# A change to a kernel

A Trainium2 kernel in raw Bass. Each change is traced through the code before it is run; then its result is given, and at the end why.

## The inputs

From the reference program:

~~~python
D_MODEL = 1024
BATCH = 1
SEQ = 256
DEPTH = 2
N_MIXERS = 2
N_HEADS = 16
N_KV_HEADS = 4
HEAD_DIM = D_MODEL // N_HEADS
GROUP = N_HEADS // N_KV_HEADS
QKV_DIM = (N_HEADS + 2 * N_KV_HEADS) * HEAD_DIM
WINDOW = 128
BLOCK = 128
ROPE_THETA = 10000.0
CONV_WIDTH = 3
D_FF = 2816
N_SUBLAYERS = 3
N_ADA = 3 * N_SUBLAYERS
EPS = 1e-6
N_ATTN_LAYERS = (DEPTH + 1) // 2
N_CONV_LAYERS = DEPTH // 2
kernel_name = "hybrid_swa_sink_shortconv_macaron_adaln"
_drawn_inputs = setup_inputs
def setup_inputs(seed: int = 0) -> dict:
    key = jax.random.key(seed)
    ks = jax.random.split(key, 20)
    f32 = jnp.float32
    d = D_MODEL
    nrm = lambda k, shape, fan_in: jax.random.normal(k, shape, f32) * (fan_in ** -0.5)
    x = jax.random.normal(ks[0], (BATCH, SEQ, d), f32)
    c = jax.random.normal(ks[1], (BATCH, d), f32)
    positions = (jnp.arange(SEQ, dtype=jnp.int32)[None, :]
                 + jax.random.randint(ks[2], (BATCH, 1), 0, 4096, dtype=jnp.int32))
    norm_gain = 1.0 + 0.05 * jax.random.normal(ks[3], (DEPTH, N_SUBLAYERS, d), f32)
    w_ada = nrm(ks[4], (DEPTH, d, N_ADA * d), d)
    b_ada = 0.02 * jax.random.normal(ks[5], (DEPTH, N_ADA * d), f32)
    w_ffn_up = nrm(ks[6], (DEPTH, 2, d, 2 * D_FF), d)
    w_ffn_down = nrm(ks[7], (DEPTH, 2, D_FF, d), D_FF)
    attn_w_qkv = nrm(ks[8], (N_ATTN_LAYERS, d, QKV_DIM), d)
    attn_b_qkv = 0.02 * jax.random.normal(ks[9], (N_ATTN_LAYERS, QKV_DIM), f32)
    attn_q_gain = 1.0 + 0.05 * jax.random.normal(ks[10], (N_ATTN_LAYERS, HEAD_DIM), f32)
    attn_k_gain = 1.0 + 0.05 * jax.random.normal(ks[11], (N_ATTN_LAYERS, HEAD_DIM), f32)
    attn_sinks = 0.5 * jax.random.normal(ks[12], (N_ATTN_LAYERS, N_HEADS), f32)
    attn_w_o = nrm(ks[13], (N_ATTN_LAYERS, N_HEADS * HEAD_DIM, d), N_HEADS * HEAD_DIM)
    attn_b_o = 0.02 * jax.random.normal(ks[14], (N_ATTN_LAYERS, d), f32)
    conv_w_in = nrm(ks[15], (N_CONV_LAYERS, d, 3 * d), d)
    conv_w = nrm(ks[16], (N_CONV_LAYERS, CONV_WIDTH, d), CONV_WIDTH)
    conv_w_out = nrm(ks[17], (N_CONV_LAYERS, d, d), d)
    return {"x": x, "c": c, "positions": positions, "norm_gain": norm_gain,
            "w_ada": w_ada, "b_ada": b_ada, "w_ffn_up": w_ffn_up, "w_ffn_down": w_ffn_down,
            "attn_w_qkv": attn_w_qkv, "attn_b_qkv": attn_b_qkv, "attn_q_gain": attn_q_gain,
            "attn_k_gain": attn_k_gain, "attn_sinks": attn_sinks, "attn_w_o": attn_w_o,
            "attn_b_o": attn_b_o, "conv_w_in": conv_w_in, "conv_w": conv_w,
            "conv_w_out": conv_w_out}
def setup_inputs(seed=0):
    import zlib
    import numpy as np
    out = dict(_drawn_inputs(seed))
    spreads = {}
    factors = {'attn_b_qkv': 3.461,
     'attn_q_gain': 7.375,
     'attn_k_gain': 8.0,
     'attn_sinks': 38.248,
     'attn_b_o': 3.785}
    for name, (base, spread) in spreads.items():
        noise = np.random.default_rng([zlib.crc32(name.encode()), seed]).standard_normal(out[name].shape)
        drawn = base * np.exp(spread * noise) if base else spread * noise
        out[name] = __import__('jax').numpy.asarray(drawn.astype(out[name].dtype))
    for name, factor in factors.items():
        out[name] = (out[name] * factor).astype(out[name].dtype)
    return out
~~~

## The kernel

This version passes the check below. Parts that the changes do not touch are left out, as marked.

~~~python
from contextlib import ExitStack
import math
import numpy as np
import concourse.bass as bass
from concourse import mybir
from concourse.alu_op_type import AluOpType as ALU
F32 = mybir.dt.float32
F32R = mybir.dt.float32r
I32 = mybir.dt.int32
ACT = mybir.ActivationFunctionType
AX = mybir.AxisListType
P = 128
D = 1024
T = 256
KC = D // P
FF = 2816
NF = FF // P
HEADS, KV, HD = 16, 4, 64
GROUP = HEADS // KV
HALF = HD // 2
EPS = 1e-6
N_ADA = 9
UP = 2 * KC * P
DN = D
AW = 512
AC = AW // P
KH = KC // 2
ADA_UNITS = 2 * N_ADA * D // AW
N_ADA_START = 2 * D // AW
MASKED = -3.0e38
FFN0, ATTN, FFN1, FFN2, CONV, FFN3 = range(6)
UPS = [NF, 6, NF, NF, 12, NF]
DOWNS = [NF, KC, NF, NF, KC, NF]
U0 = [sum(UPS[:n]) for n in range(6)]
D0 = [sum(DOWNS[:n]) for n in range(6)]
N_UP, N_DOWN = sum(UPS), sum(DOWNS)
FFN_NUMBER = {FFN0: 0, FFN1: 1, FFN2: 2, FFN3: 3}
ADA_OF = {FFN0: (N_ADA_START, NF // 2)}
ADA_ATTN = N_ADA_START + NF // 2
# ... lines 40 to 42 left out
COLS = {}
# ... lines 44 to 49 left out
N_COLS = _at
S_COLS = 3 * P
def build(nc, x_t, cols_d, pos_d, bv_d, ident_d, ones_d, heads_d, mask_d, w_ada, w_up, w_down, w_qkv, w_o,
# ... lines 53 to 55 left out
    def first_row(ph):
        return FFN_NUMBER[ph] * NF if ph in FFN_NUMBER else 0
    with ExitStack() as ctx:
        def sb(name, shape, dt=F32):
            return ctx.enter_context(nc.sbuf_tensor(name, shape, dt))
        def sem(name):
            return ctx.enter_context(nc.semaphore(name))
# ... lines 63 to 68 left out
        ada_raw = sb("ada_raw", [P, 2, KH * AW])
        ada_sum = sb("ada_sum", [P, AW])
        mod = sb("mod", [P, 2 * N_ADA * KC])
        cols = sb("cols", [P, N_COLS])
        c_act = sb("c_act", [P, KC])
# ... lines 74 to 76 left out
        ones_c = sb("ones_c", [P, 1])
# ... lines 78 to 99 left out
        qk_n = sb("qk_n", [P, 2 * T])
# ... lines 101 to 121 left out
        acc = [ctx.enter_context(nc.psum_tensor(f"acc{n}", [P, 2 * T], F32)) for n in range(4)]
        pair = [ctx.enter_context(nc.psum_tensor(f"pair{n}", [P, 2 * T], F32)) for n in range(2)]
        stat = ctx.enter_context(nc.psum_tensor("stat", [P, 2 * T], F32))
        aux = ctx.enter_context(nc.psum_tensor("aux", [P, 2 * T], F32))
# ... lines 126 to 137 left out
        c_done = sem("c_done")
        ada_step = sem("ada_step")
        ada_red = sem("ada_red")
        ada_fin = sem("ada_fin")
        x_done, sq_done, mean_done, rstd_done = sem("x_done"), sem("sq_done"), sem("mean_done"), sem("rstd_done")
        ln_done, xs_done, hh_done, h_done = sem("ln_done"), sem("xs_done"), sem("hh_done"), sem("h_done")
        col_step = sem("col_step")
        gate_done, prod_done, ah_done, al_done = sem("gate_done"), sem("prod_done"), sem("ah_done"), sem("al_done")
        tab_step, tab_done = sem("tab_step"), sem("tab_done")
        biased, squared, head_mean, head_rstd, rope_step, rot_done = (sem(n) for n in (
            "biased", "squared", "head_mean", "head_rstd", "rope_step", "rot_done"))
        v_done, scored, masked, soft_step, exp_done, norm_done = (sem(n) for n in (
            "v_done", "scored", "masked", "soft_step", "exp_done", "norm_done"))
        shift_done, pt_ready, pt_done, pv_done, of_done, oh_done, ol_done = (sem(n) for n in (
            "shift_done", "pt_ready", "pt_done", "pv_done", "of_done", "oh_done", "ol_done"))
        cv_c, cv_in, cv_step, cv_pad = sem("cv_c"), sem("cv_in"), sem("cv_step"), sem("cv_pad")
        def col(name, a=0, n=None):
            lo, hi = COLS[name]
            return cols[:, lo + a:hi if n is None else lo + a + n]
        def mod_cols(layer, v):
            at = (layer * N_ADA + v) * KC
            return mod[:, at:at + KC]
        N_CONST_DMAS = 4
        start_slots = [(ada_raw[:, 0, :], ada_in[0]), (ada_raw[:, 1, :], ada_in[1]),
                       (xs[:, :, :].rearrange("p k t -> p (k t)"), start_in[0]),
                       (probs[:, :, :, :].rearrange("p a g n -> p (a g n)")[:, 0:KH * AW], start_in[1])]
        norm_of = {FFN0: (0, 0), ATTN: (0, 1), FFN1: (0, 2), FFN2: (1, 0), CONV: (1, 1), FFN3: (1, 2)}
        block = ctx.enter_context(nc.Block())
        def ada_bank(n):
            return acc[n] if isinstance(n, int) and n < N_ADA_START else aux
        @block.sync
        def _(sp):
            def load_up(ph, f, s):
                n = U0[ph] + f
                if not isinstance(n, int) or n >= 2:
                    sp.wait_ge(up_lo_done, n - 1)
                sp.dma_start(up_raw[:, s, :],
                             up_of[ph][bass.ds(first_row(ph) + f, 1), :, :].rearrange("a p n -> p (a n)")
                             ).then_inc(up_in[s], 16)
            def load_down(ph, f, s):
                n = D0[ph] + f
                if not isinstance(n, int) or n >= 2:
                    sp.wait_ge(dn_lo_done, n - 1)
                sp.dma_start(dn_raw[:, s, :],
                             down_of[ph][bass.ds(first_row(ph) + f, 1), :, :].rearrange("a p n -> p (a n)")
                             ).then_inc(dn_in[s], 16)
            def load_start(h):
                slot, landed = start_slots[h % 4]
                if h >= 4:
                    if h % 2:
                        sp.wait_ge(ada_red, (h - 4) // 2 + 1)
                    else:
                        sp.wait_ge(ada_step, 4 * (h - 4) + 2 * KH)
                sp.dma_start(slot, w_ada[h, :, :]).then_inc(landed, 16)
            sp.dma_start(cols[:, :], cols_d).then_inc(cols_in, 16)
            sp.dma_start(pos[:, :], pos_d.partition_broadcast(P)).then_inc(pos_in, 16)
            for h in range(4):
                load_start(h)
            sp.dma_start(x[:, :, :], x_t.rearrange("(k p) t -> p k t", p=P)).then_inc(x_in, 16)
            sp.dma_start(mean_w[:, :], ones_d).then_inc(mean_w_in, 16)
            for h in range(4, 2 * N_ADA_START):
                load_start(h)
            load_up(FFN0, 0, 0)
            load_up(FFN0, 1, 1)
            load_down(FFN0, 0, 0)
            sp.dma_start(bv[:, :], bv_d.partition_broadcast(P)).then_inc(consts_in, 16)
            sp.dma_start(ident[:, :], ident_d).then_inc(consts_in, 16)
            sp.dma_start(head_w[:, :], heads_d).then_inc(consts_in, 16)
            sp.dma_start(mask[:, :], mask_d).then_inc(consts_in, 16)
            def ffn_loads(ph, ups_there=False):
                if not ups_there:
                    load_up(ph, 0, 0)
                    load_up(ph, 1, 1)
                if ph != FFN0:
                    load_down(ph, 0, 0)
                with sp.Fori(1, NF // 2) as i:
                    load_up(ph, 2 * i, 0)
                    load_down(ph, 2 * i - 1, 1)
                    load_up(ph, 2 * i + 1, 1)
                    load_down(ph, 2 * i, 0)
                load_down(ph, NF - 1, 1)
            ffn_loads(FFN0, ups_there=True)
            for kind, n in (("u", 0), ("d", 0), ("u", 1), ("u", 2), ("d", 1), ("u", 3), ("d", 2), ("u", 4),
                            ("u", 5), ("d", 3), ("next", 0), ("next", 1), ("d", 4), ("d", 5), ("d", 6), ("d", 7)):
                if kind == "next":
                    load_up(FFN1, n, n)
                else:
                    (load_up if kind == "u" else load_down)(ATTN, n, n % 2)
            ffn_loads(FFN1, ups_there=True)
            ffn_loads(FFN2)
            for i in range(4):
# ... lines 229 to 236 left out
            for j in range(KC):
                sp.wait_ge(x_done, 6 * KC + j + 1 - KC)
                sp.dma_start(out_t[j * P:(j + 1) * P, :], x[:, j, :]).then_inc(stored, 16)
            sp.wait_ge(stored, 16 * KC)
        @block.scalar
        def _(act):
            def round_up(n, s):
                if isinstance(n, int) and n >= N_UP:
                    return
                act.wait_ge(up_in[s], 8 * (n - s) + 16)
                if not isinstance(n, int) or n >= 2:
                    act.wait_ge(up_done, n - 1)
                nc.scalar.activation(up_hi[:, s, :], up_raw[:, s, :], ACT.Copy).then_inc(up_hi_done, 1)
            def round_down(n, s):
                if isinstance(n, int) and n >= N_DOWN:
                    return
                act.wait_ge(dn_in[s], 8 * (n - s) + 16)
                if not isinstance(n, int) or n >= 2:
                    act.wait_ge(dn_done, n - 1)
                nc.scalar.activation(dn_hi[:, s, :], dn_raw[:, s, :], ACT.Copy).then_inc(dn_hi_done, 1)
            def load_table(function):
                nc.scalar.activation(table[:, :], col("eps"), function)
            def load_half(n, s):
                if isinstance(n, int) and n >= ADA_UNITS:
                    return
                if isinstance(n, int) and n == N_ADA_START:
                    act.wait_ge(ada_red, 3)
                else:
                    act.wait_ge(ada_step, 8 * n + 4 * s - 4)
                act.dma_start(ada_raw[:, s, :],
                              w_ada[bass.ds(2 * n + s, 1), :, :].rearrange("a p n -> p (a n)")
                              ).then_inc(ada_in[s], 16)
            def squares(ph):
                load_table(ACT.Ln)
                for j in range(KC):
                    if ph == FFN0:
                        if j == 0:
                            act.wait_ge(x_in, 16)
                    else:
                        act.wait_ge(x_done, (ph - 1) * KC + j + 1)
                    nc.scalar.activation(sq[:, j, :], x[:, j, :], ACT.Square).then_inc(sq_done, 1)
            def scale(ph):
                act.wait_ge(mean_done, ph + 1)
                nc.scalar.activation(ln_ms[:, :], stat[:, 0:T], ACT.Ln, bias=col("eps")).then_inc(ln_done, 1)
                act.wait_ge(ln_done, ph + 1)
                nc.scalar.activation(rstd[:, :], ln_ms[:, :], ACT.Exp, scale=-0.5).then_inc(rstd_done, 1)
            def shifted(ph):
                layer, sub = norm_of[ph]
                shift = mod_cols(layer, 3 * sub)
                for j in range(KC):
                    act.wait_ge(xs_done, ph * KC + j + 1)
                    nc.scalar.activation(h_hi[:, j, :], xs[:, j, :], ACT.Identity,
                                         bias=shift[:, j:j + 1]).then_inc(hh_done, 1)
                if ph in FFN_NUMBER:
                    load_table(ACT.Silu)
            def norm(ph):
                squares(ph)
                scale(ph)
                shifted(ph)
            def hidden(ph, f, s):
                g = FFN_NUMBER[ph] * NF + f
                act.wait_ge(up_done, U0[ph] + f + 1)
                nc.scalar.activation(gate_s[:, s, :], pair[s][:, 0:T], ACT.Silu).then_inc(gate_done, 1)
                if not isinstance(f, int) or f >= 2:
                    act.wait_ge(dn_done, D0[ph] + f - 1)
                act.wait_ge(prod_done, g + 1)
                nc.scalar.activation(a_hi[:, s, :], prod[:, s, :], ACT.Copy).then_inc(ah_done, 1)
            def ffn(ph):
                first, count = ADA_OF[ph]
                def period(f, s, n):
                    hidden(ph, f, s)
                    round_up(U0[ph] + f + 2, s)
                    round_down(D0[ph] + f + 1, 1 - s)
                    if n is not None:
                        load_half(n + 1, s)
                last = NF // 2 - 1
                if ph != FFN0:
                    norm(ph)
                if ph == FFN2:
                    round_down(D0[ph], 0)
                    load_half(first, 1)
                stop = min(last, count - 1) if count else last
                period(0, 0, first if count else None)
                period(1, 1, first if count else None)
                with act.Fori(1, stop) as i:
                    period(2 * i, 0, first + i if count else None)
                    period(2 * i + 1, 1, first + i if count else None)
                for i in range(stop, last):
                    period(2 * i, 0, first + i if i < count else None)
                    period(2 * i + 1, 1, first + i if i < count else None)
                period(NF - 2, 0, first + last if count > last else None)
                hidden(ph, NF - 1, 1)
                round_up(U0[ph] + NF + 1, 1)
            act.wait_ge(cols_in, 16)
            nc.scalar.activation(c_act[:, :], col("c"), ACT.Silu).then_inc(c_done, 1)
            act.wait_ge(tab_step, 8)
            for t in range(2):
# ... lines 334 to 345 left out
            def bias_square(n, b):
                act.wait_ge(up_done, U0[ATTN] + (1 if n == 0 else n + 2))
                if n >= 1:
                    act.wait_ge(rope_step, 5 * n)
                for t in range(2):
                    ins = nc.scalar.activation(qk_t[:, t * T:(t + 1) * T], pair[(0 if n == 0 else n + 1) % 2][:, t * T:(t + 1) * T],
                                               ACT.Identity, bias=b[:, t:t + 1]).then_inc(biased, 1)
                act.wait_ge(biased, 2 * n + 2)
                nc.scalar.activation(qk_sq[:, :], qk_t[:, :], ACT.Square).then_inc(squared, 1)
            def head_scale(n):
                act.wait_ge(head_mean, n + 1)
                nc.scalar.activation(qk_r[:, :], stat[:, 0:T], ACT.Ln, bias=col("eps")).then_inc(head_rstd, 1)
                act.wait_ge(head_rstd, 2 * n + 1)
                nc.scalar.activation(qk_r[:, :], qk_r[:, :], ACT.Exp, scale=-0.5).then_inc(head_rstd, 1)
            def exps(r):
                act.wait_ge(soft_step, 5 * r + 5)
                s = r % 2
                for b in range(2):
                    for g in range(KV):
                        e = probs[:, s, g, 0:P] if b == 0 else probs[:, s, g, P:S_COLS]
                        nc.scalar.activation(e, e, ACT.Exp, bias=nm_col[:, s, b * KV + g:b * KV + g + 1],
                                             accum_out=su_col[:, s, b * KV + g:b * KV + g + 1]).then_inc(exp_done, 1)
                nc.scalar.activation(es_col[:, s, :], sd_col[:, s, :], ACT.Exp).then_inc(exp_done, 1)
            def outputs(r):
                for g in range(KV):
                    n = KV * r + g
                    act.wait_ge(pt_ready, n + 1)
                    if n >= 2:
                        act.wait_ge(pv_done, n - 1)
                    nc.scalar.activation(p_t[:, g % 2, :], acc[2 + g % 2][:, 0:S_COLS], ACT.Copy).then_inc(pt_done, 1)
                    if g % 2:
                        t = 2 * r + g // 2
# ... lines 378 to 409 left out
            for i in range(KC // 2):
                for s in range(2):
# ... lines 412 to 414 left out
                    round_up(U0[CONV] + u + 2, u % 2)
                    if s == 0 and i:
                        round_down(D0[CONV] + 2 * i - 1, 1)
                for s in range(2):
                    act.wait_ge(cv_step, 10 * i + 2 * s + 8)
                    if s == 0 and i:
                        act.wait_ge(dn_done, D0[CONV] + 2 * i)
                    nc.scalar.activation(a_hi[:, s, :], cv_y[:, s, :], ACT.Copy).then_inc(ah_done, 1)
# ... lines 423 to 429 left out
        def _(dve):
            def rest_up(n, s):
                if isinstance(n, int) and n >= N_UP:
                    return
                dve.wait_ge(up_hi_done, n + 1)
                nc.vector.tensor_tensor(up_lo[:, s, :], up_raw[:, s, :], up_hi[:, s, :].bitcast(F32),
                                        ALU.subtract).then_inc(up_lo_done, 1)
            def rest_down(n, s):
                if isinstance(n, int) and n >= N_DOWN:
                    return
                dve.wait_ge(dn_hi_done, n + 1)
                nc.vector.tensor_tensor(dn_lo[:, s, :], dn_raw[:, s, :], dn_hi[:, s, :].bitcast(F32),
                                        ALU.subtract).then_inc(dn_lo_done, 1)
            def keep_mod(n):
                dve.wait_ge(ada_red, n + 1)
                nc.vector.tensor_tensor(mod[:, bass.ds(AC * n, AC)], ada_bank(n)[:, 0:AC],
                                        cols[:, bass.ds(COLS["b_ada"][0] + AC * n, AC)],
                                        ALU.add).then_inc(ada_fin, 1)
            def ada_half(n, s, keep=True):
                if s == 0 and keep:
                    keep_mod(n - 1)
                slot = ada_raw[:, s, :]
                if isinstance(n, int) and n < N_ADA_START:
                    slot, landed = start_slots[2 * n % 4]
                    dve.wait_ge(landed, 16 * (n // 2 + 1))
                else:
                    dve.wait_ge(ada_in[s], 16 * (n - 1))
                for k in range(KH):
                    w = slot[:, k * AW:(k + 1) * AW]
                    c = c_act[:, s * KH + k:s * KH + k + 1]
                    if s == 0 and k == 0:
                        nc.vector.tensor_scalar(ada_sum[:, :], w, c, None, ALU.mult).then_inc(ada_step, 1)
                    else:
                        dve.wait_ge(ada_step, 8 * n + 4 * s + k)
                        whole = isinstance(n, int) and n < N_ADA_START and k == KH - 1
                        nc.vector.scalar_tensor_tensor(out=ada_sum[:, :], in0=w, scalar=c, in1=ada_sum[:, :],
                                                       op0=ALU.mult, op1=ALU.add).then_inc(ada_step, 1 + KH * whole)
            small = [0]
            def column(ins):
                ins.then_inc(col_step, 1)
                small[0] += 1
                dve.wait_ge(col_step, small[0])
            def prepare(ph, units):
                layer, sub = norm_of[ph]
                dve.wait_ge(ada_fin, units)
                column(nc.vector.scalar_tensor_tensor(
                    out=a_col[:, :], in0=mod_cols(layer, 3 * sub + 1), scalar=1.0,
                    in1=col("gain", (3 * layer + sub) * KC, KC), op0=ALU.add, op1=ALU.mult))
            def add_output(ph):
                layer, sub = norm_of[ph]
                column(nc.vector.tensor_scalar(g_col[:, :], mod_cols(layer, 3 * sub + 2),
                                               0.5 if ph in FFN_NUMBER else 1.0, None, ALU.mult))
                for j in range(KC):
                    if j % 2 == 0 and j < KC - 2:
                        dve.wait_ge(bank_done, 3 * ph + j // 2 + 1)
                    elif j == KC - 2:
                        dve.wait_ge(dn_done, D0[ph] + DOWNS[ph])
                    nc.vector.scalar_tensor_tensor(out=x[:, j, :], in0=acc[j // 2][:, (j % 2) * T:(j % 2 + 1) * T],
                                                   scalar=g_col[:, j:j + 1], in1=x[:, j, :],
                                                   op0=ALU.mult, op1=ALU.add).then_inc(x_done, 1)
            def norm(ph):
                dve.wait_ge(rstd_done, ph + 1)
                layer, sub = norm_of[ph]
                shift = mod_cols(layer, 3 * sub)
                def rest(j):
                    dve.wait_ge(hh_done, ph * KC + j + 1)
                    nc.vector.scalar_tensor_tensor(out=h_lo[:, j, :], in0=xs[:, j, :], scalar=shift[:, j:j + 1],
                                                   in1=h_hi[:, j, :].bitcast(F32), op0=ALU.add,
                                                   op1=ALU.subtract).then_inc(h_done, 1)
                for j in range(KC):
                    nc.vector.scalar_tensor_tensor(out=xs[:, j, :], in0=x[:, j, :], scalar=a_col[:, j:j + 1],
                                                   in1=rstd[:, :], op0=ALU.mult, op1=ALU.mult).then_inc(xs_done, 1)
                    if j >= 2:
                        rest(j - 2)
                rest(KC - 2)
                rest(KC - 1)
            def hidden(ph, f, s):
                g = FFN_NUMBER[ph] * NF + f
                dve.wait_ge(gate_done, g + 1)
                nc.vector.tensor_tensor(prod[:, s, :], gate_s[:, s, :], pair[s][:, T:2 * T], ALU.mult).then_inc(prod_done, 1)
                dve.wait_ge(ah_done, AH0[ph] + f + 1)
                nc.vector.tensor_tensor(a_lo[:, s, :], prod[:, s, :], a_hi[:, s, :].bitcast(F32),
                                        ALU.subtract).then_inc(al_done, 1)
            def ffn(ph, rest_first):
                first, count = ADA_OF[ph]
                if ph != FFN0:
                    norm(ph)
                if rest_first:
                    rest_down(D0[ph], 0)
                if PENDING_HALF[ph] is not None:
                    ada_half(PENDING_HALF[ph], 1)
                def period(f, s, n, keep=True):
                    hidden(ph, f, s)
                    if n is not None:
                        ada_half(n, s, keep)
                    rest_up(U0[ph] + f + 2, s)
                    rest_down(D0[ph] + f + 1, 1 - s)
                last = NF // 2 - 1
                period(0, 0, first if count else None, KEEP_FIRST[ph])
                period(1, 1, first if count else None)
                with dve.Fori(1, min(last, count) if count else last) as i:
                    period(2 * i, 0, first + i if count else None)
                    period(2 * i + 1, 1, first + i if count else None)
                if count and count < last:
                    period(2 * count, 0, None)
                    keep_mod(first + count - 1)
                    period(2 * count + 1, 1, None)
                    for f in range(2 * count + 2, 2 * last):
                        period(f, f % 2, None)
                period(NF - 2, 0, first + last if count > last else None)
                hidden(ph, NF - 1, 1)
                add_output(ph)
                rest_up(U0[ph] + NF + 1, 1)
            PENDING_HALF = {ph: None for ph in ADA_OF}
            PENDING_HALF[FFN2] = ADA_OF[FFN1][0] + NF // 2 - 1
            KEEP_FIRST = {FFN0: False, FFN1: False, FFN2: True, FFN3: False}
            nc.vector.memset(ones_c[:, :], 1.0).then_inc(cv_pad, 1)
            nc.vector.memset(cv_u[:, :, 0:2], 0.0).then_inc(cv_pad, 1)
            dve.wait_ge(cols_in, 16)
            dve.wait_ge(pos_in, 16)
            two_pi = 2 * math.pi
            part1 = 6.28125
            part2 = float(np.float32(round((two_pi - part1) * 2 ** 19) / 2 ** 19))
            part3 = float(np.float32(two_pi - part1 - part2))
            magic = 1.5 * 2 ** 23
            steps = [0]
            def angle(ins):
                ins.then_inc(tab_step, 1)
                steps[0] += 1
                dve.wait_ge(tab_step, steps[0])
            angle(nc.vector.tensor_scalar(ang[:, 0, :], pos[:, :], col("inv_freq"), None, ALU.mult))
            angle(nc.vector.tensor_scalar(ang[:, 1, :], ang[:, 0, :], 1 / two_pi, magic, ALU.mult, ALU.add))
            angle(nc.vector.tensor_scalar(ang[:, 1, :], ang[:, 1, :], magic, None, ALU.subtract))
            for part in (part1, part2, part3):
                angle(nc.vector.scalar_tensor_tensor(out=ang[:, 0, :], in0=ang[:, 1, :], scalar=-part, in1=ang[:, 0, :],
                                                     op0=ALU.mult, op1=ALU.add))
            pi = float(np.nextafter(np.float32(math.pi), np.float32(0)))
            angle(nc.vector.tensor_scalar(ang[:, 0, :], ang[:, 0, :], pi, -pi, ALU.min, ALU.max))
            angle(nc.vector.scalar_tensor_tensor(out=ang[:, 1, :], in0=ang[:, 0, :], scalar=-1.0, in1=ang[:, 0, :],
                                                 op0=ALU.mult, op1=ALU.max))
            dve.wait_ge(c_done, 1)
            for n in range(N_ADA_START):
                if n:
                    dve.wait_ge(ada_red, n)
                ada_half(n, 0, keep=False)
            for n in range(N_ADA_START):
                keep_mod(n)
            rest_up(0, 0)
            prepare(FFN0, N_ADA_START)
            norm(FFN0)
            rest_up(1, 1)
            rest_down(0, 0)
            ffn(FFN0, False)
            rope = [0]
            def rotate(n, gain, dst):
                def step(ins):
                    ins.then_inc(rope_step, 1)
                    rope[0] += 1
                dve.wait_ge(head_rstd, 2 * n + 2)
                for t in range(2):
                    step(nc.vector.scalar_tensor_tensor(out=qk_n[:, t * T:(t + 1) * T], in0=qk_t[:, t * T:(t + 1) * T],
                                                        scalar=gain[:, t:t + 1], in1=qk_r[:, :],
                                                        op0=ALU.mult, op1=ALU.mult))
                dve.wait_ge(rope_step, rope[0])
                step(nc.vector.tensor_tensor(qk_c[:, :], qk_n[:, :], cos2[:, :], ALU.mult))
                step(nc.vector.tensor_tensor(qk_s[:, :], qk_n[:, :], sin2[:, :], ALU.mult))
                dve.wait_ge(rope_step, rope[0])
                step(nc.vector.tensor_tensor(dst[:, 0:T], qk_c[:, 0:T], qk_s[:, T:2 * T], ALU.subtract))
                nc.vector.tensor_tensor(dst[:, T:2 * T], qk_c[:, T:2 * T], qk_s[:, 0:T], ALU.add).then_inc(rot_done, 1)
            def softmax_columns(r):
                s = r % 2
                for g in range(KV):
                    dve.wait_ge(scored, KV * r + g + 1)
                    nc.vector.scalar_tensor_tensor(out=probs[:, s, g, :], in0=acc[g % 2][:, 0:S_COLS], scalar=HD ** -0.5,
                                                   in1=mask[:, :], op0=ALU.mult, op1=ALU.add).then_inc(masked, 1)
                dve.wait_ge(masked, KV * r + KV)
                nc.vector.tensor_reduce(m_col[:, s, 0:KV], probs[:, s, :, 0:P], AX.X, ALU.max).then_inc(soft_step, 1)
# ... lines 607 to 610 left out
                dve.wait_ge(soft_step, 5 * r + 3)
                nc.vector.tensor_scalar(nm_col[:, s, :], m_col[:, s, :], -1.0, None, ALU.mult).then_inc(soft_step, 1)
                nc.vector.tensor_tensor(sd_col[:, s, :], sink, m_col[:, s, :], ALU.subtract).then_inc(soft_step, 1)
            def normalise(r):
                s = r % 2
                dve.wait_ge(exp_done, 9 * r + 9)
                column(nc.vector.tensor_tensor(de_col[:, s, :], su_col[:, s, :], es_col[:, s, :], ALU.add))
                column(nc.vector.reciprocal(ri_col[:, s, :], de_col[:, s, :]))
                for g in range(KV):
                    for b in range(2):
                        e = probs[:, s, g, 0:P] if b == 0 else probs[:, s, g, P:S_COLS]
                        nc.vector.tensor_scalar(e, e, ri_col[:, s, b * KV + g:b * KV + g + 1], None,
                                                ALU.mult).then_inc(norm_done, 1)
            def rest_outputs(r):
                for t in (2 * r, 2 * r + 1):
                    dve.wait_ge(oh_done, t + 1)
                    nc.vector.tensor_tensor(o_lo[:, t, :], o_f[:, t, :], o_hi[:, t, :].bitcast(F32),
                                            ALU.subtract).then_inc(ol_done, 1)
            prepare(ATTN, N_ADA_START + 6)
            norm(ATTN)
            dve.wait_ge(consts_in, 16 * N_CONST_DMAS)
            rest_down(D0[ATTN], 0)
            ada_half(ADA_ATTN - 1, 1)
            rest_up(U0[ATTN] + 2, 0)
            dve.wait_ge(up_done, U0[ATTN] + 2)
            for b in range(2):
                nc.vector.tensor_tensor(v_sb[:, b, :], pair[1][:, b * T:(b + 1) * T], bv[:, :], ALU.add).then_inc(v_done, 1)
            rest_up(U0[ATTN] + 3, 1)
            rotate(0, col("k_gain"), k_rot)
# ... lines 640 to 668 left out
            for i in range(KC // 2):
                def conv(s):
# ... lines 671 to 674 left out
                    nc.vector.tensor_tensor(u[:, 2:2 + T], gate_s[:, s, :], pair[(3 * i + s) % 2][:, T:2 * T],
                                            ALU.mult).then_inc(cv_in, 1)
                    dve.wait_ge(cv_in, j + 1)
                    for w in range(3):
                        tap = col("conv_w", w * KC + j, 1)
                        if w == 0:
                            nc.vector.tensor_scalar(prod[:, s, :], u[:, 0:T], tap, None, ALU.mult).then_inc(cv_step, 1)
                        else:
                            dve.wait_ge(cv_step, n0[0])
                            nc.vector.scalar_tensor_tensor(out=prod[:, s, :], in0=u[:, w:w + T], scalar=tap,
                                                           in1=prod[:, s, :], op0=ALU.mult, op1=ALU.add).then_inc(cv_step, 1)
                        n0[0] += 1
                n0 = [10 * i]
# ... lines 688 to 691 left out
                conv(1)
                rest_up(U0[CONV] + 3 * i + 3, (3 * i + 3) % 2)
                dve.wait_ge(up_done, U0[CONV] + 3 * i + 3)
                dve.wait_ge(cv_step, n0[0])
                for s in range(2):
                    nc.vector.tensor_tensor(cv_y[:, s, :], prod[:, s, :], pair[(3 * i + 2) % 2][:, s * T:(s + 1) * T],
                                            ALU.mult).then_inc(cv_step, 2)
                    n0[0] += 2
                for s in range(2):
                    dve.wait_ge(ah_done, AH0[CONV] + 2 * i + s + 1)
                    nc.vector.tensor_tensor(a_lo[:, s, :], cv_y[:, s, :], a_hi[:, s, :].bitcast(F32),
                                            ALU.subtract).then_inc(al_done, 1)
                rest_up(U0[CONV] + 3 * i + 4, (3 * i + 4) % 2)
                if i:
                    rest_down(D0[CONV] + 2 * i, 0)
# ... lines 707 to 709 left out
            prepare(FFN3, ADA_UNITS)
            ffn(FFN3, False)
        @block.tensor
        def _(pe):
            def three(out, w_hi, w_lo, m_hi, m_lo, start, stop):
                nc.tensor.matmul(out, w_hi, m_hi, start=start, stop=False, skip_group_check=True)
                nc.tensor.matmul(out, w_hi, m_lo, start=False, stop=False, skip_group_check=True)
                return nc.tensor.matmul(out, w_lo, m_hi, start=False, stop=stop, skip_group_check=True)
            def up(ph, f, s, first=False):
                pe.wait_ge(up_lo_done, U0[ph] + f + 1)
                for k in range(KC):
                    if first:
                        pe.wait_ge(h_done, ph * KC + k + 1)
                    for c in range(2):
                        at = (2 * k + c) * P
                        ins = three(pair[s][:, c * T:(c + 1) * T], up_hi[:, s, at:at + P], up_lo[:, s, at:at + P],
                                    h_hi[:, k, :], h_lo[:, k, :], k == 0 and c == 0, k == KC - 1)
                ins.then_inc(up_done, 1)
            def down(n, s, m_hi, m_lo, first=False, last=False):
                pe.wait_ge(dn_lo_done, n + 1)
                for j in range(KC):
                    ins = three(acc[j // 2][:, (j % 2) * T:(j % 2 + 1) * T], dn_hi[:, s, j * P:(j + 1) * P],
                                dn_lo[:, s, j * P:(j + 1) * P], m_hi, m_lo, first and j % 2 == 0, last)
                    if last and j % 2 and j < KC - 1:
                        ins.then_inc(bank_done, 1)
                ins.then_inc(dn_done, 1)
            def norm(ph):
                for j in range(KC):
                    pe.wait_ge(sq_done, ph * KC + j + 1)
                    ins = nc.tensor.matmul(stat[:, 0:T], mean_w[:, :], sq[:, j, :], start=j == 0, stop=j == KC - 1)
                ins.then_inc(mean_done, 1)
            def ada_reduce(n):
                pe.wait_ge(ada_step, 8 * n + 8)
                if not isinstance(n, int) or n >= 1:
                    pe.wait_ge(ada_fin, n)
                for c in range(AC):
                    ins = nc.tensor.matmul(aux[:, c:c + 1], ada_sum[:, c * P:(c + 1) * P], ones_c[:, :],
                                           start=True, stop=True)
                ins.then_inc(ada_red, 1)
            def ada_start(n):
                slot, landed = start_slots[(2 * n + 1) % 4]
                pe.wait_ge(landed, 16 * (n // 2 + 1))
                for k in range(KH):
                    for c in range(AC):
                        nc.tensor.matmul(acc[n][:, c:c + 1], slot[:, k * AW + c * P:k * AW + (c + 1) * P],
                                         c_act[:, KH + k:KH + k + 1], start=k == 0 and c == 0, stop=False,
                                         skip_group_check=True)
                pe.wait_ge(ada_step, 8 * n + 8)
                for c in range(AC):
                    ins = nc.tensor.matmul(acc[n][:, c:c + 1], ada_sum[:, c * P:(c + 1) * P], ones_c[:, :],
                                           start=False, stop=True, skip_group_check=True)
                ins.then_inc(ada_red, 1)
            def ffn(ph, reduce_first):
                first, count = ADA_OF[ph]
                def up_f(f, s):
                    if not isinstance(f, int) or f >= 2:
                        pe.wait_ge(prod_done, FFN_NUMBER[ph] * NF + f - 1)
                    up(ph, f, s, isinstance(f, int) and f == 0)
                def down_f(f, s, **kw):
                    pe.wait_ge(al_done, AH0[ph] + f + 1)
                    down(D0[ph] + f, s, a_hi[:, s, :], a_lo[:, s, :], **kw)
                if ph != FFN0:
                    norm(ph)
                up_f(0, 0)
                if reduce_first:
                    ada_reduce(first - 1)
                up_f(1, 1)
                down_f(0, 0, first=True)
                last = NF // 2 - 1
                def body(i, reduce):
                    up_f(2 * i, 0)
                    if reduce:
                        ada_reduce(first + i - 1)
                    down_f(2 * i - 1, 1)
                    up_f(2 * i + 1, 1)
                    down_f(2 * i, 0)
                stop = min(last, count) if count else last
                with pe.Fori(1, stop) as i:
                    body(i, count > 0)
                for i in range(stop, last):
                    body(i, i == count)
                up_f(NF - 2, 0)
                if count > last:
                    ada_reduce(first + last - 1)
                down_f(NF - 3, 1)
                up_f(NF - 1, 1)
                down_f(NF - 2, 0)
                down_f(NF - 1, 1, last=True)
            pe.wait_ge(cv_pad, 1)
            pe.wait_ge(c_done, 1)
            for n in range(N_ADA_START):
                ada_start(n)
                if n == 1:
                    pe.wait_ge(mean_w_in, 16)
                    norm(FFN0)
            ffn(FFN0, False)
            pe.wait_ge(consts_in, 16 * N_CONST_DMAS)
            def head_norm(n):
                pe.wait_ge(squared, n + 1)
                if n:
                    pe.wait_ge(head_rstd, 2 * n - 1)
                for t in range(2):
                    ins = nc.tensor.matmul(stat[:, 0:T], head_w[:, :], qk_sq[:, t * T:(t + 1) * T],
                                           start=t == 0, stop=t == 1)
                ins.then_inc(head_mean, 1)
            def scores(r):
                pe.wait_ge(rot_done, r + 2)
                q = q_rot[:, r % 2, :]
                for g in range(KV):
# ... lines 819 to 821 left out
                    for b in range(2):
                        out = acc[g % 2][:, b * P:S_COLS if b else P]
                        for t in range(2):
                            ins = nc.tensor.matmul(out, q[rows, t * T + b * P:t * T + (b + 1) * P],
                                                   k_rot[rows, t * T:t * T + (b + 1) * P],
                                                   start=t == 0, stop=t == 1)
                    ins.then_inc(scored, 1)
            def turn(r, g):
                n = KV * r + g
                pe.wait_ge(norm_done, 2 * n + 2)
                if n >= 2:
                    pe.wait_ge(pt_done, n - 1)
                for c in range(3):
                    ins = nc.tensor.transpose(acc[2 + g % 2][:, c * P:(c + 1) * P],
                                              probs[:, r % 2, g, c * P:(c + 1) * P], ident[:, :])
                ins.then_inc(pt_ready, 1)
            def weigh(r, g):
                n = KV * r + g
# ... lines 840 to 846 left out
                for b, c, start, stop in ((0, 0, True, True), (0, 1, True, False), (1, 2, False, True)):
                    q = 0 if c == 0 else P
                    ins = nc.tensor.matmul(aux[rows, q:q + P], v_sb[:, b, g * HD:(g + 1) * HD],
                                           p_t[:, g % 2, c * P:(c + 1) * P], start=start, stop=stop)
                ins.then_inc(pv_done, 1)
            def heads(r):
                turn(r, 0)
                for g in range(KV):
                    if g + 1 < KV:
                        turn(r, g + 1)
                    weigh(r, g)
# ... lines 858 to 860 left out
            for b in range(2):
                for k in range(KC):
# ... lines 863 to 869 left out
                    ins = nc.tensor.matmul(out, h_hi[:, k, blk], up_lo[:, 1, at:at + T], start=False, stop=k == KC - 1,
                                           skip_group_check=True)
            ins.then_inc(up_done, 1)
            ada_reduce(ADA_ATTN - 1)
            head_norm(0)
# ... lines 875 to 900 left out
            def down_pair(i):
                for s in range(2):
                    t = 2 * i + s
                    pe.wait_ge(al_done, AH0[CONV] + t + 1)
                    down(D0[CONV] + t, s, a_hi[:, s, :], a_lo[:, s, :], first=t == 0, last=t == KC - 1)
# ... lines 906 to 920 left out
def kernel(x, c, positions, norm_gain, w_ada, b_ada, w_ffn_up, w_ffn_down, attn_w_qkv, attn_b_qkv,
# ... lines 922 to 925 left out
    def chunks(v):
        return np.asarray(v).reshape(-1, KC, P).transpose(2, 0, 1).reshape(P, -1)
# ... lines 928 to 930 left out
    def per_half(g):
        return np.broadcast_to(np.asarray(g)[0].reshape(1, 2, HALF).transpose(0, 2, 1), (KV, HALF, 2)).reshape(P, 2)
# ... lines 933 to 935 left out
    parts = {
# ... lines 937 to 939 left out
        "inv_freq": np.tile(inv, KV)[:, None], "half_pi": np.full((P, 1), math.pi / 2, f32),
# ... lines 941 to 974 left out
    aps = [nc.dram_tensor(n, a.shape, mybir.dt.from_np(a.dtype), kind="ExternalInput").ap() for n, a in arrays.items()]
    aps.append(nc.dram_tensor("out_t", (D, T), F32, kind="ExternalOutput").ap())
# ... lines 977 to 980 left out
~~~

## The check

Each version is built for the chip and then run in the instruction-level simulator with its race detector on. The run must end, and the outputs must be finite and agree with the reference within bounds. A version can fail by a data race, a semaphore race, a deadlock, NaN or inf, wrong values, a read of memory that it has not written, or a refusal by the build. The simulator fills memory that was never written with NaN and refuses most reads of bytes that still belong to an earlier tile.

## Change 1, to the kernel above

~~~diff
--- before.py
+++ after.py
@@ -163,6 +163,8 @@
                        (probs[:, :, :, :].rearrange("p a g n -> p (a g n)")[:, 0:KH * AW], start_in[1])]
         norm_of = {FFN0: (0, 0), ATTN: (0, 1), FFN1: (0, 2), FFN2: (1, 0), CONV: (1, 1), FFN3: (1, 2)}
         block = ctx.enter_context(nc.Block())
+        def ada_total(n):
+            return qk_n[:, :] if isinstance(n, int) and n < N_ADA_START and n % 2 else ada_sum[:, :]
         def ada_bank(n):
             return acc[n] if isinstance(n, int) and n < N_ADA_START else aux
         @block.sync
@@ -184,10 +186,7 @@
             def load_start(h):
                 slot, landed = start_slots[h % 4]
                 if h >= 4:
-                    if h % 2:
-                        sp.wait_ge(ada_red, (h - 4) // 2 + 1)
-                    else:
-                        sp.wait_ge(ada_step, 4 * (h - 4) + 2 * KH)
+                    sp.wait_ge(ada_step, KH * (h - 3))
                 sp.dma_start(slot, w_ada[h, :, :]).then_inc(landed, 16)
             sp.dma_start(cols[:, :], cols_d).then_inc(cols_in, 16)
             sp.dma_start(pos[:, :], pos_d.partition_broadcast(P)).then_inc(pos_in, 16)
@@ -195,7 +194,7 @@
                 load_start(h)
             sp.dma_start(x[:, :, :], x_t.rearrange("(k p) t -> p k t", p=P)).then_inc(x_in, 16)
             sp.dma_start(mean_w[:, :], ones_d).then_inc(mean_w_in, 16)
-            for h in range(4, 2 * N_ADA_START):
+            for h in (4, 5, 7, 6):
                 load_start(h)
             load_up(FFN0, 0, 0)
             load_up(FFN0, 1, 1)
@@ -260,7 +259,7 @@
                 if isinstance(n, int) and n >= ADA_UNITS:
                     return
                 if isinstance(n, int) and n == N_ADA_START:
-                    act.wait_ge(ada_red, 3)
+                    act.wait_ge(ada_step, KH * (5 + s))
                 else:
                     act.wait_ge(ada_step, 8 * n + 4 * s - 4)
                 act.dma_start(ada_raw[:, s, :],
@@ -448,22 +447,23 @@
             def ada_half(n, s, keep=True):
                 if s == 0 and keep:
                     keep_mod(n - 1)
-                slot = ada_raw[:, s, :]
                 if isinstance(n, int) and n < N_ADA_START:
-                    slot, landed = start_slots[2 * n % 4]
+                    slot, landed = start_slots[(2 * n + s) % 4]
                     dve.wait_ge(landed, 16 * (n // 2 + 1))
                 else:
+                    slot = ada_raw[:, s, :]
                     dve.wait_ge(ada_in[s], 16 * (n - 1))
+                total = ada_total(n)
                 for k in range(KH):
                     w = slot[:, k * AW:(k + 1) * AW]
                     c = c_act[:, s * KH + k:s * KH + k + 1]
                     if s == 0 and k == 0:
-                        nc.vector.tensor_scalar(ada_sum[:, :], w, c, None, ALU.mult).then_inc(ada_step, 1)
+                        nc.vector.tensor_scalar(total, w, c, None, ALU.mult).then_inc(ada_step, 1)
                     else:
                         dve.wait_ge(ada_step, 8 * n + 4 * s + k)
-                        whole = isinstance(n, int) and n < N_ADA_START and k == KH - 1
-                        nc.vector.scalar_tensor_tensor(out=ada_sum[:, :], in0=w, scalar=c, in1=ada_sum[:, :],
-                                                       op0=ALU.mult, op1=ALU.add).then_inc(ada_step, 1 + KH * whole)
+                        ends = isinstance(n, int) and n == N_ADA_START - 1 and k == KH - 1
+                        nc.vector.scalar_tensor_tensor(out=total, in0=w, scalar=c, in1=total,
+                                                       op0=ALU.mult, op1=ALU.add).then_inc(ada_step, 1 + KH * ends)
             small = [0]
             def column(ins):
                 ins.then_inc(col_step, 1)
@@ -569,12 +569,14 @@
                                                  op0=ALU.mult, op1=ALU.max))
             dve.wait_ge(c_done, 1)
             for n in range(N_ADA_START):
-                if n:
-                    dve.wait_ge(ada_red, n)
+                if n >= 2:
+                    dve.wait_ge(ada_red, n - 1)
                 ada_half(n, 0, keep=False)
+                if n < N_ADA_START - 1:
+                    ada_half(n, 1)
+            rest_up(0, 0)
             for n in range(N_ADA_START):
                 keep_mod(n)
-            rest_up(0, 0)
             prepare(FFN0, N_ADA_START)
             norm(FFN0)
             rest_up(1, 1)
@@ -747,17 +749,19 @@
                                            start=True, stop=True)
                 ins.then_inc(ada_red, 1)
             def ada_start(n):
-                slot, landed = start_slots[(2 * n + 1) % 4]
-                pe.wait_ge(landed, 16 * (n // 2 + 1))
-                for k in range(KH):
-                    for c in range(AC):
-                        nc.tensor.matmul(acc[n][:, c:c + 1], slot[:, k * AW + c * P:k * AW + (c + 1) * P],
-                                         c_act[:, KH + k:KH + k + 1], start=k == 0 and c == 0, stop=False,
-                                         skip_group_check=True)
+                last = n == N_ADA_START - 1
+                if last:
+                    slot, landed = start_slots[(2 * n + 1) % 4]
+                    pe.wait_ge(landed, 16 * (n // 2 + 1))
+                    for k in range(KH):
+                        for c in range(AC):
+                            nc.tensor.matmul(acc[n][:, c:c + 1], slot[:, k * AW + c * P:k * AW + (c + 1) * P],
+                                             c_act[:, KH + k:KH + k + 1], start=k == 0 and c == 0, stop=False,
+                                             skip_group_check=True)
                 pe.wait_ge(ada_step, 8 * n + 8)
                 for c in range(AC):
-                    ins = nc.tensor.matmul(acc[n][:, c:c + 1], ada_sum[:, c * P:(c + 1) * P], ones_c[:, :],
-                                           start=False, stop=True, skip_group_check=True)
+                    ins = nc.tensor.matmul(acc[n][:, c:c + 1], ada_total(n)[:, c * P:(c + 1) * P], ones_c[:, :],
+                                           start=not last and c == 0, stop=True, skip_group_check=True)
                 ins.then_inc(ada_red, 1)
             def ffn(ph, reduce_first):
                 first, count = ADA_OF[ph]
~~~

### Trace

1. The diff, hunk by hunk.
   - New `ada_total(n)`: `qk_n` for start units 1 and 3, otherwise `ada_sum`.
   - `load_start`: the wait becomes `ada_step >= KH * (h - 3)` for every h >= 4.
   - Load order becomes 4, 5, 7, 6.
   - `load_half(4, s)`: `ada_red >= 3` becomes `ada_step >= 4 * (5 + s)`.
   - `ada_half`: slot `(2n+s) % 4`, accumulator `total`, and the extra increment KH only in unit 3.
   - Vector start loop: halves 0 and 1 for units 0 to 2, half 0 for unit 3; wait `ada_red >= n - 1` from n = 2; `rest_up(0, 0)` moves ahead of the `keep_mod` calls.
   - `ada_start`: TensorE takes raw weights only for unit 3. Banks `acc[0..3]`, with start at c == 0 for units 0 to 2.

2. Constants: `N_ADA_START` = 2·1024/512 = 4, KH = 4, AC = 4, `ADA_UNITS` = 36. Start halves are h = 0..7. Slots: 0 is `ada_raw` 0, 1 is `ada_raw` 1, 2 is `xs`, 3 is `probs`.

3. `ada_step` counts. Each half adds 4, so h0 to h5 end at 4, 8, 12, 16, 20, 24. Unit 3 half 0 goes 25, 26, 27, then `1 + KH * ends` = 5 gives 32. The wait `8 * n + 4 * s + k` for unit 0 half 1 k 0 is 4; unit 1 half 0 k 1 is 9; unit 2 half 1 k 3 is 23; unit 3 k 3 is 27. Each equals the count before its instruction. Unit 4 in FFN0 begins with 33, and its k = 1 waits 33. All agree.

4. Do the SP loads overwrite a slot still being read? h = 4 waits 4 (h0 done), h = 5 waits 8 (h1), h = 7 waits 16 (h3), h = 6 waits 12 (h2). TensorE no longer reads h1, h3 or h5, so the removed `ada_red` waits protect nothing. The condition `KH * (h - 3)` closes all four slots.

5. Landing waits. Vector waits `16 * (n // 2 + 1)`: units 0 and 1 wait 16 on their two slots; unit 2 waits 32 on `ada_in[0]` and `ada_in[1]`; unit 3 waits 32 on `start_in[0]`; TensorE waits 32 on `start_in[1]` for h7. Could two DMAs in flight share a semaphore? h4 is issued after Vector consumed h0, itself after `ada_in[0] >= 16`; the other slots behave alike. The Trainium skill (DMA: Bandwidth & Descriptors) warns that two transfers in flight on one semaphore can fill each other's count; here no pair is in flight together.

6. `load_half(4, s)` on ACT. s = 0 waits 20: h4 in `ada_raw[:, 0]` is consumed. s = 1 waits 24: h5 in `ada_raw[:, 1]` is consumed. These also imply that the previous DMA on `ada_in[s]` reached 32. The new load makes it 48, and Vector for n = 4 waits 16·3 = 48. `load_half(5, 0)` waits 36, the end of unit 4 half 0. The calls for unit 4 are probably in lines 334 to 345, left out; the values hold wherever they stand.

7. Accumulator reuse. Unit 2 begins `ada_sum` with `tensor_scalar`, which has no own wait on `ada_step`. Does TensorE still read unit 0's sum? `if n >= 2: dve.wait_ge(ada_red, n - 1)` gives `ada_red >= 1`, attached to the last matmul of unit 0. Unit 3 waits 2, which covers `qk_n` of unit 1. Unit 4 in FFN0 writes `ada_sum` after `keep_mod(3)` waited `ada_red >= 4`. Closed on both buffers.

8. Unit 1 half 0 k 0 is issued without waiting for count 8. It writes `qk_n`, not `ada_sum`, so no data hazard with unit 0. Could its increment supply the eighth count before unit 0's last instruction finished? VectorE's queue is strict FIFO per the Trainium skill (PSUM — Partial Sum Buffer), and the DVE page has the next operation start only after the pipe empties. Both increments come from that one engine, and the unit 0 instruction is ahead. The same holds between units 1 and 2, with another gate in between. No foreign increment of `ada_step` exists in the printed code.

9. `qk_n` itself: `[P, 2 * T]` = 512 fp32 columns, equal to AW, so both the Vector output and the four 128-column stationary slices fit. No allocation grows. Its printed users are `rotate` steps in the attention phase, on Vector, after `keep_mod(3)`. Could `ang` or another early buffer be a view of `qk_n`? Allocation lines 78 to 99 and 101 to 121 are left out, so this cannot be confirmed; the printed uses name them separately. First access in each start unit is the `tensor_scalar` write at k = 0, so no unwritten read.

10. TensorE, units 0 to 2. It waits 8, 16, 24, exactly both halves summed. c = 0 has `start=True`, clearing the bits of the whole 2 KiB bank on all four quadrants (M = 128) and overwriting column 0. c = 1..3 have `start=False` with clear bits and distinct columns, so they overwrite. Stale bits from an earlier kernel are cleared by c = 0. Correct.

11. Unit 3. `last` is true: raw h7 matmuls with start only at k = 0, c = 0, accumulating 4 chunks with `c_act[:, 4..7]`. The final matmuls have `start=not last and c == 0` = False and add the `qk_n` sum of h6. Their wait is 32, met by the increment of 5. Both halves enter once. For units 0 to 2 Vector uses `s * KH + k`, so `c_act` 4..7 for half 1. No half is lost or doubled.

12. Deadlock question. Vector reaches 16 with only landed h0 to h3. TensorE does unit 0 at 8 and unit 1 at 16, then `norm(FFN0)` waits for ACT's squares. Vector unit 2 needs `ada_red` 1 and h4, h5; unit 3 needs `ada_red` 2 and h6. Neither needs the norm. Even if ACT waited for 24 before its squares, 24 is reachable. SP waiting 16 before 12 is harmless: nothing needed to reach 16 is behind it.

13. `rest_up(0, 0)` before `keep_mod`. It needs `up_hi_done >= 1`, so ACT's rounding of unit 0, whose call is in left-out lines. Would ACT need something from `keep_mod` first? `keep_mod` yields only `mod` and `ada_fin`. ACT reads `mod` in `shifted`, after `xs_done`, which already came after `rest_up` in the old order. `ada_fin` is awaited by `prepare` and `ada_reduce` in the printed lines. TensorE can reach `ada_red` 4 since Vector's 32 counts precede `rest_up`. `load_up(FFN0, 0, 0)` follows h6's load. No cycle in printed lines.

14. Slots given back. `xs` is written by `norm(FFN0)` after `keep_mod(3)`, so after h6 is consumed. `probs` is written in attention, after h7's matmuls. `keep_mod(n)` reads `acc[n]` after `ada_red >= n + 1`, while TensorE works in other banks; the first down matmuls of FFN0 depend on `al_done`, after all four. No bank meeting.

15. Operands and symbolic indices. `ada_total` short-circuits on `isinstance`, giving `ada_sum` for loop indices; `ada_reduce` reads `ada_sum` for n >= 4, which matches. Vector operands are full-partition SBUF tensors starting at partition 0, fp32, legal. The sums stay fp32, so rounding hardly moves.

16. Weighing. No printed place fails. The riskiest new access is Vector's write of `ada_sum` in unit 2, and of `qk_n` in unit 3, beside TensorE's reads; `dve.wait_ge(ada_red, n - 1)` closes both. The remaining doubt is a hidden alias of `qk_n` in left-out allocation lines. The forecast is that the version should pass.

Verdict before the run: it passes the check (chance of passing: 90 in 100).

### Result

The version passed the check.

## Why change 1 passed

A near version failed with a semaphore race:

~~~text
SemaphoreRace: DVE (I-1481) waits for semaphore $122 ada_step >= 25, which can be met by DVE (I-1476) (incremented it to 24), PE (I-2722) (incremented it to 28) and also by DVE (I-1476) (incremented it to 24), DVE (I-1479) (incremented it to 29): on hardware the wait may pass after either.
~~~

From that version to this one:

~~~diff
--- before.py
+++ after.py
@@ -462,6 +462,7 @@
                     else:
                         dve.wait_ge(ada_step, 8 * n + 4 * s + k)
+                        ends = isinstance(n, int) and n == N_ADA_START - 1 and k == KH - 1
                         nc.vector.scalar_tensor_tensor(out=total, in0=w, scalar=c, in1=total,
-                                                       op0=ALU.mult, op1=ALU.add).then_inc(ada_step, 1)
+                                                       op0=ALU.mult, op1=ALU.add).then_inc(ada_step, 1 + KH * ends)
             small = [0]
             def column(ins):
@@ -755,8 +756,7 @@
                     for k in range(KH):
                         for c in range(AC):
-                            ins = nc.tensor.matmul(acc[n][:, c:c + 1], slot[:, k * AW + c * P:k * AW + (c + 1) * P],
-                                                   c_act[:, KH + k:KH + k + 1], start=k == 0 and c == 0, stop=False,
-                                                   skip_group_check=True)
-                    ins.then_inc(ada_step, KH)
+                            nc.tensor.matmul(acc[n][:, c:c + 1], slot[:, k * AW + c * P:k * AW + (c + 1) * P],
+                                             c_act[:, KH + k:KH + k + 1], start=k == 0 and c == 0, stop=False,
+                                             skip_group_check=True)
                 pe.wait_ge(ada_step, 8 * n + 8)
                 for c in range(AC):
~~~

`ada_step` is where this change could most easily have broken. The waits `dve.wait_ge(ada_step, 8 * n + 4 * s + k)` order each read of `total` after the previous write only if no other increment can stand in for the Vector increments that they count.

Unit 3 has no Vector half 1, yet unit 4 starts from 32, so four counts must be supplied. `then_inc(ada_step, 1 + KH * ends)` supplies them on Vector's own last instruction, 27 to 32.

The near version supplied them from TensorE, with `ins.then_inc(ada_step, KH)` after the raw matmuls. Those matmuls are ordered only after unit 2's count of 24 and the landing of the last weights, not after Vector's first instruction of unit 3. Hence the message: the wait for 25 can be met by PE (24 to 28) or by DVE I-1479. If PE's came first, Vector could read `total` before its first product was there.

The deciding rule, a wait that different increments can meet, comes from the message. The Trainium skill (VectorE: DVE Perf Modes) adds that the DRAIN does not make a same-engine read-after-write safe, so that wait matters.

Buffer reuse holds too: `dve.wait_ge(ada_red, n - 1)` keeps unit 2 off `ada_sum` and unit 3 off `qk_n` until TensorE has read them.

The trace in hindsight. The forecast was right. Steps 3 and 8 decided it: 25, 26, 27, then 32, with no foreign increment of `ada_step`. Step 8 overstates one support: "the next operation start only after the pipe empties". The Trainium skill says a next op that is not held starts earlier. The step stands on the strict FIFO and the single incrementing engine. Steps 6, 12 and 13 rested partly on left-out ACT lines, and step 9 on left-out allocations. The pass settles, for the simulator, the doubts about deadlock and about an alias of `qk_n`. A chip run is not run.

To carry over. When work moves between engines and a counted semaphore must still reach its old total, check which engine supplies the missing counts and whether they can arrive early enough to satisfy another engine's intermediate wait.
